# A hybrid attention network ending in a 32-expert routed feed-forward layer

A Trainium2 kernel in Tile, and a series of changes to it. Each change is traced through the code, then its result is given.

The kernel runs two blocks of token mixers and then a mixture of 32 experts. In most dense products a float32 weight is split into a high and a low part in `whi`/`wlo` pairs, and several matmuls accumulate into one PSUM tile. In `experts`, one loop interleaves the gate-up products of expert `e + 1` with the activation and down products of expert `e` and with `scatter` for expert `e - 1`. Its weight chunks pass through a ring of eleven `raw` slots, and counters in Python decide when a load or a split may be issued. Tile adds the semaphores and grants the slots, and around `experts` `tc.manual_schedule` keeps TensorE, ScalarE and VectorE in the written order.

## The inputs

The reference program's inputs, by name, type and shape:

~~~text
x: float32 [1, 256, 1024]
meta_tokens: float32 [16, 1024]
norm_gains: float32 [2, 6, 1024]
w_ffn_in: float32 [2, 2, 1024, 5632]
w_ffn_out: float32 [2, 2, 2816, 1024]
gla_w_in: float32 [1, 1024, 3088]
gla_w_gate: float32 [1, 16, 512]
gla_b_gate: float32 [1, 512]
gla_norm: float32 [1, 256]
gla_w_out: float32 [1, 1024, 1024]
kv_norm: float32 [1024]
w_kv: float32 [1024, 512]
swa_w_q: float32 [1, 1024, 1024]
swa_sinks: float32 [1, 16]
swa_w_out: float32 [1, 1024, 1024]
w_in_2: float32 [1, 1024, 5632]
b_in_2: float32 [1, 5632]
lb_logits_2: float32 [2, 512]
hg_norm_g_2: float32 [1, 512]
rel_bias_2: float32 [32, 8]
w_proj_a_2: float32 [1, 512, 1024]
w_proj_b_2: float32 [1, 512, 1024]
w_out_2: float32 [1, 1024, 1024]
ln1_g_2: float32 [1, 1024]
ln1_b_2: float32 [1, 1024]
w_group_2: float32 [1, 1024, 4]
b_group_2: float32 [1, 4]
w_expert_2: float32 [1, 1024, 32]
b_expert_2: float32 [1, 32]
w_gate_up_2: float32 [1, 32, 1024, 1024]
w_down_2: float32 [1, 32, 512, 1024]
ln2_g_2: float32 [1, 1024]
ln2_b_2: float32 [1, 1024]
~~~

## The kernel

This version passes the check below. Parts that the changes do not touch are left out, as marked.

~~~python
import math
from contextlib import ExitStack, contextmanager
import numpy as np
import concourse.bass as bass
import concourse.tile as tile
from concourse import mybir
F32 = mybir.dt.float32
F32R = mybir.dt.float32r
AF = mybir.ActivationFunctionType
ALU = mybir.AluOpType
AX = mybir.AxisListType.X
PSUM = bass.MemoryType.PSUM
P = 128
D = 1024
KT = D // P
NM = 16
S = 256
L = NM + S
DFF = 2816
NF = DFF // P
EPS = 1e-6
CH = 2048
HALF = 1024
NEG = -1e30
NE = 32
CAP = 64
ALPHA = 2.0 ** 0.25
CUTS = ((0, NM), (NM, P), (NM + P, P))
NATIVE_GU = (1,)
NATIVE_DN = ()
RAW2 = 6
WHL2 = 1
SCATTER = {2: (0, 0), 4: (0, 1), 8: (1, 0), 9: (1, 1)}
XQ = 12
GATHER = {
    (0, 5): (0,), (0, 6): (1,), (1, 5): (2,), (2, 5): (3,),
    (3, 4): (4,), (3, 5): (5,), (3, 6): (6,), (3, 7): (7,),
}
class Weights:
    def __init__(self, raw, n):
        self.raw, self.n, self.parts = raw, n, {}
    def __call__(self, c, n):
        hi, lo = self.parts[c // HALF]
        c %= HALF
        return hi[:, c : c + n], lo[:, c : c + n]
class Net:
    def __init__(self, nc, tc, A, ctx):
        self.nc, self.tc, self.A, self.ctx = nc, tc, A, ctx
        self.V, self.TT = nc.vector, nc.vector.tensor_tensor
        self.stt, self.act = nc.vector.scalar_tensor_tensor, nc.scalar.activation
        self.mmul = nc.tensor.matmul
        self.c = {}
        pool = lambda name, bufs: ctx.enter_context(tc.tile_pool(name=name, bufs=bufs))
        self.const = pool("const", 1)
        self.raw = pool("raw", 5)
        self.whl = pool("whl", 4)
        self.yp = pool("yp", 1)
        self.rings, self.pairs, self.turn, self.half = [self.raw], [self.whl], 0, 0
    @contextmanager
    def dense_pools(self):
        with ExitStack() as st:
            pool = lambda **k: st.enter_context(self.tc.tile_pool(**k))
            self.xp = pool(name="xp", bufs=1)
            self.h = self.xp.tile([P, KT, L], F32, name="h")
            self.tmp = pool(name="tmp", bufs=2)
            self.pmm = pool(name="pmm", bufs=5, space=PSUM)
            self.pax = pool(name="pax", bufs=3, space=PSUM)
            self.xh = self.xp.tile([P, KT, L], F32R, name="xh")
            self.xl = self.xp.tile([P, KT, L], F32R, name="xl")
            yield
    def consts(self, pool, names):
        for k in names:
            ap = self.A[k]
            shape = list(ap.shape)
            if k.startswith("mask_b"):
                n = shape[1] * shape[2]
                raw = self.raw.tile([P, CH], F32, tag="raw", name="raw_mask")[:, :n]
                self.nc.gpsimd.dma_start(raw, ap)
                t = pool.tile(shape, mybir.dt.uint8, name="c_" + k)
                self.V.tensor_copy(t, raw.rearrange("p (l t) -> p l t", t=P))
            else:
                t = pool.tile(shape, F32, name="c_" + k)
                self.nc.gpsimd.dma_start(t, ap)
            self.c[k] = t
    def mm(self, name="mm"):
        return self.pmm.tile([P, 512], F32, tag="mm", name=name)
    def ax(self, name="ax"):
        return self.pax.tile([P, 512], F32, tag="ax", name=name)
    def t(self, n, bufs=7):
        return self.tmp.tile([P, L], F32, tag="t", name="t", bufs=bufs)[:, :n]
    def work(self, n, tag):
        return self.tmp.tile([P, L], F32, tag=tag, name=tag)[:, :n]
    def ln_exp(self, after):
        with self.tc.issue_after(after.ins):
            self.nc.scalar.preload_act_table_set("natural_log_exp_and_others")
    def split(self, hi, lo, src):
        self.nc.scalar.copy(hi, src)
        self.TT(lo, src, hi.bitcast(F32), op=ALU.subtract)
    def load(self, ap, n=CH, start=True):
        ring = self.rings[self.turn % len(self.rings)]
        self.turn += 1
        raw = ring.tile([P, CH], F32, tag="raw", name="raw")
        if start:
            self.nc.sync.dma_start(raw[:, :n], ap)
        return Weights(raw, n)
    def split_weights(self, w, native=()):
        for i, c in enumerate(range(0, w.n, HALF)):
# ... lines 108 to 112 left out
            hi = ring.tile([P, HALF], F32R, tag="whi", name="whi")
            lo = ring.tile([P, HALF], F32R, tag="wlo", name="wlo")
# ... lines 115 to 117 left out
    def weights(self, ap, n, native=()):
        return self.split_weights(self.load(ap, n), native)
    def mm3(self, ps, w, x, start, stop):
        self.mmul(ps, w[0], x[0], start=start, stop=False)
        self.mmul(ps, w[0], x[1], start=False, stop=False)
        self.mmul(ps, w[1], x[0], start=False, stop=stop)
# ... lines 124 to 138 left out
    def square(self, src, T):
        sq = self.t(T)
        self.act(sq, src, AF.Square)
        return sq
    def add_sq(self, acc, src, T, first):
        if first:
            self.act(acc, src, AF.Square)
        else:
            sq = self.square(src, T)
            self.TT(acc, acc, sq, op=ALU.add)
    def linear(self, get, nk, ntile, x, T, evac, lead=False, first=None):
        ps = {}
        def step(w, i, m, k):
            if k == 0:
                ps[m] = self.mm()[:, :T]
            xk = (x[0][:, k, :T], x[1][:, k, :T])
            self.mm3(ps[m], w((k * 2 + i) * P, P), xk, k == 0, k == nk - 1)
            if k == nk - 1:
                if first and m == 0:
                    first()
                evac(m, ps[m])
# ... lines 160 to 186 left out
    def split_x(self, j, k, T):
        src = self.h[:, k, L - T :]
        hi, lo = self.xh[:, k, :T], self.xl[:, k, :T]
        if j is None:
            self.split(hi, lo, src)
            return
        g = self.gains[:, j, k : k + 1]
        self.act(hi, src, AF.Copy, scale=g)
        self.stt(lo, src, g, hi.bitcast(F32), op0=ALU.mult, op1=ALU.subtract)
    def sum_sq(self, T):
        acc = self.work(T, "acc")
        for k in range(KT):
            self.add_sq(acc, self.h[:, k, L - T :], T, k == 0)
        return acc
    def rstd_h(self, T, tag="rstd"):
        return self.rstd([self.sum_sq(T)], T, D, self.eps6, tag)
    def enter(self, j, T):
        for k in range(KT):
            self.split_x(j, k, T)
# ... lines 206 to 209 left out
        def evac(m, ps):
            if m < KT - 1:
                self.add_sq(acc, ps, T, m == 0)
            else:
                last.append(self.square(ps, T))
            ins = self.nc.scalar.copy(y[:, m, :T], ps)
            if m == KT - 3:
                self.ln_exp(ins)
# ... lines 218 to 240 left out
    def ffn(self, T, layer, which, nxt, nT, r=None, between=None):
# ... lines 242 to 245 left out
        R = [r]
        def first():
            R[0] = self.rstd_h(T) if r is None else r
        with self.tc.tile_pool(name="ffn", bufs=1) as fp:
            fhi = fp.tile([P, NF, T], F32R, name="fhi")
            flo = fp.tile([P, NF, T], F32R, name="flo")
# ... lines 252 to 265 left out
            def get(c):
                if idx == 0 and c < 2:
                    return self.split_weights(self.early[c])
                return self.weights(A["w_ffn_in"][idx, c], CH)
# ... lines 270 to 275 left out
    def by_token(self, v, vM, vA, c0):
        pv = self.ax("pv")
        for n, (t0, tn) in enumerate(CUTS):
            self.nc.tensor.transpose(
                pv[:tn, n * P : n * P + P], v[:, t0 : t0 + tn], self.c["ident"]
            )
        self.nc.scalar.copy(vM[:, c0 : c0 + P], pv[:NM, :P])
        self.V.tensor_copy(
            vA[:, :, c0 : c0 + P], pv[:, P : 3 * P].rearrange("p (n c) -> p n c", n=2)
        )
    def gla(self):
# ... lines 287 to 289 left out
        R = []
        with self.tc.tile_pool(name="gla", bufs=1) as gp:
            sr = gp.tile([P, 8, T], F32, name="sr")
            for hd in range(4):
                qk = gp.tile([P, 2, T], F32, tag="qk", name="qk", bufs=2)
                vM = gp.tile([NM, 256], F32, tag="vM", name="vM", bufs=2)
                vA = gp.tile([P, 2, 256], F32, tag="vA", name="vA", bufs=2)
                def evac(m, ps):
                    if m < 2:
                        self.TT(qk[:, m], ps, R[0], op=ALU.mult)
                    else:
                        v = self.t(T)
                        self.TT(v, ps, R[0], op=ALU.mult)
                        self.by_token(v, vM, vA, (m - 2) * P)
# ... lines 304 to 309 left out
            def evac_r(m, ps):
                t = self.t(T)
                self.TT(t, ps, R[0], op=ALU.mult)
                self.act(sr[:, m], t, AF.Silu)
# ... lines 314 to 320 left out
    def gla_decay(self, gp, x, r):
        T = L
        wlr = self.raw.tile([P, CH], F32, tag="raw", name="wlr")[:, : KT * NM]
        self.nc.sync.dma_start(wlr, self.A["gla_w_lr"])
        lh = gp.tile([P, KT * NM], F32R, name="lh")
        ll = gp.tile([P, KT * NM], F32R, name="ll")
# ... lines 327 to 332 left out
        lr = gp.tile([NM + 1, T], F32, name="lr")
# ... lines 334 to 336 left out
        for n, (t0, tn) in enumerate(CUTS):
            z = self.ax("z")[:tn]
            self.mmul(z, lr[:, t0 : t0 + tn], self.c["gla_gate"], start=True, stop=True)
            a = gp.tile([P, 512], F32, tag="gabs", name="gabs", bufs=2)[:tn]
# ... lines 341 to 343 left out
            g = gp.tile([P, 512], F32, name=f"gk{n}")[:tn]
# ... lines 345 to 347 left out
    def gla_head(self, gp, hd, q, k, vM, vA, gk, ot):
        T, TT, stt, mmul, V = L, self.TT, self.stt, self.mmul, self.V
        hs = slice(hd * P, hd * P + P)
        w = lambda n, name: gp.tile([P, n], F32, tag=name, name=name, bufs=2)
# ... lines 352 to 361 left out
        def ex(o, i, c, s):
            bias = (ref if s < 0 else neg)[:, c : c + 1]
            self.act(o, i, AF.Exp, bias=bias, scale=s)
# ... lines 365 to 413 left out
    def rope(self, dsts, src, T, cos, sin):
        ps = self.ax("ps_rope")[:, :T]
        self.mmul(ps, self.c["rot"], src, start=True, stop=True)
        a = self.t(T)
        self.TT(a, ps, sin, op=ALU.mult)
        b = self.t(T)
        self.TT(b, src, cos, op=ALU.mult)
        for rows, dst in dsts:
            self.TT(dst, a[rows], b[rows], op=ALU.add)
    def shared_kv(self):
        T = L
        self.kz = self.blk.tile([P, 2, 2, L], F32, name="kz")
        self.vA = self.blk.tile([P, 2, 2 * P], F32, name="kvA")
        self.vM = self.blk.tile([NM, 2 * P], F32, name="kvM")
        self.nc.gpsimd.memset(self.kz, 0.0)
        R = []
        def evac(m, ps):
            t = self.t(T)
            self.TT(t, ps, R[0], op=ALU.mult)
            if m < 2:
                halves = [(slice(0, 64), 0), (slice(64, P), 1)]
                dst = [(rows, self.kz[rows, m, z]) for rows, z in halves]
                self.rope(dst, t, T, self.c["cos"], self.c["sin"])
            else:
                self.by_token(t, self.vM, self.vA, (m - 2) * P)
# ... lines 439 to 442 left out
    def swa(self):
        nc, A, T = self.nc, self.A, S
        x = (self.xh, self.xl)
        R = []
        with self.tc.tile_pool(name="swa", bufs=1) as sp:
            q = sp.tile([P, 8, T], F32, name="sq")
            oh = sp.tile([P, 8, T], F32R, name="oh")
            ol = sp.tile([P, 8, T], F32R, name="ol")
# ... lines 451 to 453 left out
            def attend(u):
                self.swa_values(sp, po, oh, ol, *u)
            for p2 in range(2):
                def evac(m, ps):
                    t = self.t(T)
                    self.TT(t, ps, R[0], op=ALU.mult)
                    dst = [(slice(0, P), q[:, p2 * 4 + m])]
                    self.rope(dst, t, T, self.c["cos_q"], self.c["sin_q"])
# ... lines 462 to 470 left out
    def swa_scores(self, sp, q, p2, n, jj):
        nk = NM + (n + 1) * P
        mask = self.c["mask_swa%d" % n]
        s = sp.tile([P, 2, 2, L], F32, tag="ss", name="ss", bufs=3)
        st = sp.tile([P, 4, 4], F32, tag="sst", name="sst", bufs=3)
# ... lines 476 to 523 left out
    def swa_values(self, sp, po, oh, ol, p2, n, jj, s):
# ... lines 525 to 527 left out
        for i, (k0, kn) in enumerate(cuts):
# ... lines 529 to 535 left out
            st = sp.tile([P, 512], F32, tag="st", name="st", bufs=3)
# ... lines 537 to 551 left out
    def first_block(self):
        with self.tc.tile_pool(name="blk1", bufs=1) as self.blk:
# ... lines 554 to 565 left out
    def second_block_consts(self):
        self.consts(self.blk, [
            "b_in", "lb", "hg_norm",
        ])
        self.consts(self.attc, ["b_tok", "flip", "mask_b2"])
        self.consts(self.const, ["w_router", "b_router", "descend", "before", "iota"])
        lv = self.raw.tile([P, CH], F32, tag="raw", name="lv")[:, : 9 * P]
        self.nc.gpsimd.dma_start(lv, self.A["levels"])
        self.c["levels"] = self.attc.tile([P, 9 * P], F32R, name="levels")
        self.nc.scalar.copy(self.c["levels"], lv)
        self.wr = self.rel_bias_tiles()
    def rel_bias_tiles(self):
        nc = self.nc
        rb = self.attc.tile([33, 8], F32, name="rb")
        nc.vector.memset(rb, NEG)
        nc.gpsimd.dma_start(rb[:32], self.A["rel_bias"])
        hot = self.raw.tile([P, CH], F32, tag="raw", name="hot")[:33, :384]
# ... lines 583 to 585 left out
        val = self.raw.tile([P, CH], F32, tag="raw", name="val")[:8, :384]
        nc.vector.tensor_copy(val, ps)
        scr = self.dram.tile([8, 384], F32, name="rb_scr")
        nc.gpsimd.dma_start(scr, val)
        wr = self.attc.tile([P, CH], F32, name="wr")
# ... lines 591 to 593 left out
    def rel_bias_flip(self, wr):
        nc = self.nc
        self.wt = self.attc.tile([P, 8, 256], F32, name="wt")
        wt = self.wt.rearrange("p h c -> p (h c)")
        for i in range(4):
            sl = slice(i * 512, i * 512 + 512)
            pf = self.ax("pf")
            nc.tensor.matmul(pf, self.c["flip"], wr[:, sl], start=True, stop=True)
            nc.vector.tensor_copy(wt[:, sl], pf)
    def lower_bound(self):
        V, TT, C = self.V, self.TT, self.c
        new = lambda n, name: self.blk.tile([P] + n, F32, name=name)
# ... lines 606 to 616 left out
    def mixers(self, right):
        nc, A, T = self.nc, self.A, S
        V, TT, stt, act, mmul = self.V, self.TT, self.stt, self.act, self.mmul
        C = self.c
        x = (self.xh, self.xl)
        bias = C["b_in"]
        nbias = self.blk.tile([P, 4], F32, name="nbias")
        V.tensor_scalar(nbias, bias[:, 4:8], -1.0, None, op0=ALU.mult)
        lb, oml = self.lower_bound()
        with self.tc.tile_pool(name="mix", bufs=1) as mp:
            def t_(n, name, dt=F32, tag=None):
                return mp.tile([P] + n, dt, tag=tag or name, name=name)
            q, k = t_([4, T], "hq"), t_([4, T], "hk")
            vv, qk = t_([2, 2, 512], "vv"), t_([8, T], "qk")
            vi, mv = vv[:, 0], vv[:, 1]
# ... lines 632 to 634 left out
            def silu(dst, src, b):
                s = self.t(T)
                act(s, src, AF.Sigmoid, bias=b)
                stt(dst, src, b, s, op0=ALU.add, op1=ALU.mult)
            def evac(m, ps):
                b = bias[:, m : m + 1]
                if m < 4:
                    silu(q[:, m], ps, b)
                elif m < 8:
                    i = m - 4
                    s, n, f = self.t(T), self.t(T), self.t(T)
                    act(s, ps, AF.Sigmoid, bias=b)
                    act(n, ps, AF.Sigmoid, bias=nbias[:, i : i + 1], scale=-1.0)
                    V.tensor_scalar(k[:, i], n, oml[:, i : i + 1], None, op0=ALU.mult)
                    act(f, s, AF.Ln, bias=lb[:, i : i + 1], scale=oml[:, i : i + 1])
                    pt = self.ax("plf")[:, : 2 * P]
# ... lines 651 to 655 left out
                    self.split(lfh[:, :, cs], lfl[:, :, cs], pv)
                elif m < 12:
                    act(sg[:, m - 8], ps, AF.Identity, bias=b)
                elif m < 16:
                    V.tensor_scalar(mq[:, m - 12], ps, b, 0.125, op0=ALU.add, op1=ALU.mult)
                elif m < 20:
                    V.tensor_scalar(mk[:, m - 16], ps, b, None, op0=ALU.add)
                else:
                    act(ga[:, m - 20, :T], ps, AF.Identity, bias=b)
            def lin(m0, m1, lead=False):
                get = lambda c: self.weights(A["w_in_2"][m0 // 2 + c], CH)
                ev = lambda m, ps: evac(m0 + m, ps)
                self.linear(get, KT, m1 - m0, x, T, ev, lead)
            def tok(dst, j):
                bb = C["b_tok"][:, j * 512 : j * 512 + 512]
                ev = lambda n, ps: TT(dst[:, n], ps, bb, op=ALU.add)
                self.linear_tok(A["w_tok_2"][j], x, ev)
            lin(4, 8, lead=True)
            lin(0, 4)
            ap = right.enter_context(self.tc.tile_pool(name="att", bufs=1, side="right"))
            at = ap.tile([P, 4, 3, P], F32, name="hat")
# ... lines 677 to 687 left out
            sg, ho = go[:, :4], go[:, 4:]
            oah, oal = t_([4, T], "oah", F32R, "hq"), t_([4, T], "oal", F32R, "hk")
            lin(8, 12)
            self.hgrn_out(at, vi, sg, ho, oah, oal)
            right.close()
            raw2 = self.tc.tile_pool(name="raw2", bufs=RAW2, side="right")
            self.raw2 = self.ctx.enter_context(raw2)
            ch, cl = t_([KT, T], "ch", F32R, "qk"), t_([KT, T], "cl", F32R, "vv")
            for c in range(4):
                wg = self.weights(A["w_in_2"][14 + c], CH)
                w = self.weights(A["w_proj"][c], CH)
                for i in range(2):
# ... lines 700 to 717 left out
                    TT(a, a, b, op=ALU.add)
                    self.split(ch[:, m], cl[:, m], a)
            ln1 = [t_([D], "ln1", tag=tag) for tag in ("hq", "hk")]
            for i in range(2):
                nc.gpsimd.dma_start(ln1[i], A["ln1"][:, i])
            z = [[self.mm("z00"), self.mm("z01")], [self.mm("z10"), self.ax("z11")]]
            def product(w, n, kk):
                ts = slice(n * P, n * P + P)
                for j in range(2):
                    wh, wl = w(kk % 2 * D + j * 512, 512)
                    mmul(z[n][j], ch[:, kk, ts], wh, start=kk == 0, stop=False)
                    mmul(z[n][j], cl[:, kk, ts], wh, start=False, stop=False)
                    mmul(z[n][j], ch[:, kk, ts], wl, start=False, stop=kk == KT - 1)
            for c in range(2):
                w = self.weights(A["w_out_2"][c], CH)
                for i in range(4):
                    product(w, i % 2, 2 * c + i // 2)
            for n in range(2):
                for kk in range(KT):
                    zk = z[n][kk // 4][:, kk % 4 * P : kk % 4 * P + P]
                    hk = self.h[:, kk, NM + n * P : NM + n * P + P]
                    mmul(zk, hk, self.scaled, start=False, stop=False)
            ws = [self.weights(A["w_out_2"][c], CH) for c in (2, 3)]
            for n in range(2):
                for kk in range(4, KT):
                    product(ws[kk // 2 - 2], n, kk)
            return self.layer_norm_route(z, ln1)
    def hgrn_scores(self, mp, at, hp, q, k, lfh, lfl):
        T = S
        V, TT, mmul, C = self.V, self.TT, self.mmul, self.c
        LV = C["levels"]
        hs = slice(2 * hp, 2 * hp + 2)
        for lv in range(9):
            if lv % 2 == 0 and lv < 8:
                exps = mp.tile([P, 2, 2, T], F32, tag="hex", name="hex", bufs=3)
                for i in range(2):
                    hc = slice((2 * hp + i) * P, (2 * hp + i) * P + P)
                    pe = self.ax("pe")
                    for n in range(2):
                        parts = ((0, lv + 1, 2),)
                        if lv == 0 and n == 0:
                            parts = ((0, 0, 1), (1, 2, 1))
                        for c, c0, cn in parts:
                            cols = LV[:, c0 * P : (c0 + cn) * P]
                            po = pe[:, (2 * n + c) * P : (2 * n + c + cn) * P]
                            mmul(po, lfh[:, n, hc], cols, start=True, stop=False)
                            mmul(po, lfl[:, n, hc], cols, start=False, stop=True)
                    self.act(
                        exps[:, :, i].rearrange("p l (n t) -> p n l t", n=2),
# ... lines 767 to 787 left out
            for i in range(2):
                for n in range(2):
                    ts = slice(n * P, n * P + P)
                    a = e[:, i, ts] if lv < 8 else k[:, 2 * hp + i, ts]
                    c = e[:, i, ts] if lv < 8 else q[:, 2 * hp + i, ts]
                    o = (2 * i + n) * P
                    mmul(ps[:, o : o + P], a, c, start=True, stop=True)
# ... lines 795 to 798 left out
    def hgrn_out(self, at, vi, sg, o, oh, ol):
        T = S
        for hd in range(4):
            hs = slice(hd * P, hd * P + P)
            po = self.ax("pho")[:, :T]
            a = at[:, hd]
            self.mmul(po, vi[:, 0, hs], a[:, :2], start=True, stop=False)
            self.mmul(po[:, P:], vi[:, 1, hs], a[:, 2], start=False, stop=True)
            r = self.rstd([self.square(po, T)], T, P, self.eps5, tag="rstd2")
            g = self.c["hg_norm"][:, hd : hd + 1]
            self.stt(o[:, hd], po, g, r, op0=ALU.mult, op1=ALU.mult)
        for hd in range(4):
            s = self.t(T)
# ... lines 812 to 816 left out
    def moba(self, mp, q, k, v, oh, ol):
        T = S
        V, mmul = self.V, self.mmul
        cols = (slice(0, P), slice(P, 3 * P))
        def scores(hd):
            hp, rows = hd // 2, slice(hd % 2 * 64, hd % 2 * 64 + 64)
            ps = self.ax("pms")
            both = mp.tile([P, 2, 512], F32, tag="hex", name="ms", bufs=3)
            s = both[:, 0, : 3 * P]
            st = mp.tile([P, 4], F32, tag="mst", name="mst", bufs=3)
            for n, cs in enumerate(cols):
# ... lines 828 to 830 left out
                V.tensor_tensor_reduce(
# ... lines 832 to 837 left out
                    op1=ALU.max,
                    accum_out=st[:, n : n + 1],
                )
            V.tensor_scalar(st[:, :2], st[:, :2], -1.0, None, op0=ALU.mult)
            for n, cs in enumerate(cols):
                m, d = st[:, n : n + 1], st[:, 2 + n : 3 + n]
                self.act(s[:, cs], s[:, cs], AF.Exp, bias=m, accum_out=d)
            V.reciprocal(st[:, 2:], st[:, 2:])
            for n, cs in enumerate(cols):
                V.tensor_scalar(s[:, cs], s[:, cs], st[:, 2 + n : 3 + n], None, op0=ALU.mult)
            return s, both[:, 1, : 3 * P]
        po = {}
        def values(hd, s, pT):
            hp, rows = hd // 2, slice(hd % 2 * 64, hd % 2 * 64 + 64)
            if hd % 2 == 0:
# ... lines 853 to 868 left out
    def layer_stats(self, pool, src):
        bs = pool.tile([P, 2, 6], F32, tag="bs", name="bs", bufs=2)
        for j in range(2):
            self.V.bn_stats(bs[:, j], src[j])
        mv = pool.tile([P, 2], F32, tag="mv", name="mv", bufs=2)
        self.V.bn_aggr(mv, bs)
        sd = pool.tile([P, 1], F32, tag="sd", name="sd", bufs=2)
        self.act(sd, mv[:, 1:2], AF.Sqrt, bias=self.eps5)
        self.V.reciprocal(sd, sd)
        return mv[:, 0:1], sd
    def normalise(self, dst, src, mean, r, g, b):
        self.stt(dst, src, mean, g, op0=ALU.subtract, op1=ALU.mult)
        self.stt(dst, dst, r, b, op0=ALU.mult, op1=ALU.add)
    def layer_norm_route(self, z, ln1):
        xt = self.yp.tile([P, 2, D], F32, tag="y", name="xt")
        xf = self.h
        with self.tc.tile_pool(name="rt", bufs=1, side="right") as rt:
# ... lines 886 to 906 left out
    def route(self, rt, pl):
# ... lines 908 to 910 left out
        C = self.c
        t_ = lambda n, name: rt.tile([P, 2] + n, F32, name=name)
# ... lines 913 to 917 left out
        def first_max(src, n, name):
            m = t_([1], name + "m")
            V.reduce_max(m, src, axis=AX)
            oh = t_([n], name + "o")
            TT(oh, src, bc(m, n), op=ALU.is_ge)
            i = t_([1], name + "i")
            order = C["descend"][:, :n].rearrange("p (o n) -> p o n", o=1)
            TT(oh, oh, order.broadcast_to([P, 2, n]), op=ALU.mult)
            V.reduce_max(i, oh, axis=AX)
            TT(oh, oh, bc(i, n), op=ALU.is_ge)
            return m, oh
# ... lines 929 to 941 left out
        small = lambda name, shape, dt=F32: self.const.tile([P] + shape, dt, name=name)
# ... lines 943 to 959 left out
        cm = rt.tile([P, 1], F32, name="cm")
# ... lines 961 to 980 left out
    def pm(self, name):
        return self.pm_pool.tile([P, 512], F32, tag="pm", name=name)
    def moe(self, xt, rank, wgt, ci, out):
        nc, tc = self.nc, self.tc
        with ExitStack() as st:
            pool = lambda **k: st.enter_context(tc.tile_pool(reuse_waits="tile", **k))
            mo = pool(name="moe", bufs=1)
            self.rings, self.turn = [self.raw2] * RAW2 + [self.raw] * 5, 0
            self.pairs, self.half = [self.whl] * 4, 0
            pacc = pool(name="pacc", bufs=1, space=PSUM)
            self.pgu = pool(name="pgu", bufs=2, space=PSUM)
            self.pm_pool = pool(name="pm", bufs=2, space=PSUM)
            xth = mo.tile([P, 2, D], F32R, name="xth")
            xtl = mo.tile([P, 2, D], F32R, name="xtl")
            ln2 = mo.tile([P, 2, D], F32, name="ln2")
            nc.gpsimd.dma_start(ln2, self.A["ln2"])
            acc = [
                [pacc.tile([P, 512], F32, name=f"acc{n}{j}") for j in range(2)]
# ... lines 999 to 1001 left out
            ET = mybir.EngineType
            engines = {ET.PE, ET.Activation, ET.DVE}
            with tc.tile_pool(**ml) as ml, tc.manual_schedule(engines=engines):
                self.experts(ml, xt, xth, xtl, rank, wgt, acc)
            rv = nc.values_load(ci[0:1, 0:1])
            with tc.If(rv > CAP):
                self.overflow(xth, xtl, rank, wgt, acc)
            self.layer_norm_out(ln2, acc, out)
    def experts(self, ml, xt, xth, xtl, rank, wgt, acc):
        nc, A, C = self.nc, self.A, self.c
        V, TT, stt, mmul, act = self.V, self.TT, self.stt, self.mmul, self.act
        tile_ = lambda shape, tag, bufs=1, dt=F32: ml.tile(
# ... lines 1014 to 1017 left out
        sch, scl = (ml.tile([P, P], F32R, name=name) for name in ("sch", "scl"))
        self.split(sch, scl, self.scaled)
        fold = ml.tile([P, CAP], F32, name="fold")
        TT(fold, C["ident"][:, :CAP], C["ident"][:, CAP:], op=ALU.add)
        pieces = []
        for e in range(NE + 1):
            if e < NE:
                pieces += [("gu", e, k) for k in range(KT)]
            if e:
# ... lines 1027 to 1029 left out
        def loads():
            ring = len(self.rings)
            while len(chunks) < nchunk and (
                len(chunks) < ring or left[len(chunks) - ring] == 0
            ):
                kind, e, k = pieces[2 * len(chunks)]
                src = A["w_gu"] if kind == "gu" else A["w_dn"]
                chunks.append(self.load(src[e, k // 2]))
        def native(i):
            kind, _, k = pieces[i]
            return k in (NATIVE_GU if kind == "gu" else NATIVE_DN)
        def splits():
            while done["split"] < len(pieces) and done["live"] < len(self.pairs):
                i = done["split"]
                done["split"] += 1
                if native(i):
                    continue
                ring = self.pairs[self.half % len(self.pairs)]
                self.half += 1
                hi = ring.tile([P, HALF], F32R, tag="whi", name="whi")
                lo = ring.tile([P, HALF], F32R, tag="wlo", name="wlo")
                w = chunks[i // 2]
                self.split(hi, lo, w.raw[:, i % 2 * D : i % 2 * D + D])
                w.parts[i % 2] = (hi, lo)
                done["live"] += 1
                left[i // 2] -= 1
                loads()
        def product(i, pss, xs, first, last):
            w = chunks[i // 2]
            for j in range(2):
                sl = slice(j * 512, j * 512 + 512)
                if native(i):
                    wj = w.raw[:, i % 2 * D + j * 512 : i % 2 * D + j * 512 + 512]
                    mmul(pss[j], xs.bitcast(F32), wj, start=first, stop=last)
                else:
                    hi, lo = w.parts[i % 2]
                    mmul(pss[j], xs, hi[:, sl], start=first, stop=False)
                    mmul(pss[j], xs, lo[:, sl], start=False, stop=last)
            if native(i):
                left[i // 2] -= 1
            else:
                done["live"] -= 1
            loads()
        G, xq = {}, {}
        def one_hot(q):
            es = slice(4 * q, 4 * q + 4)
            G[q] = tile_([P, 2, 4, 2, CAP], "G", 2, F32R)
            io = C["iota"].rearrange("p (o c) -> p o c", o=1).broadcast_to([P, 4, CAP])
            for z in range(2):
                for n in range(2):
                    col = rank[:, n, es].rearrange("p (e o) -> p e o", o=1)
                    col = col.broadcast_to([P, 4, CAP])
                    TT(G[q][:, n, :, z], io, col, op=ALU.is_equal)
        def gather(q, k):
            ps = self.pm("pg")
            for z, src in enumerate((xth, xtl)):
                for n in range(2):
                    pz = ps[:, z * 256 : z * 256 + 256]
                    xk = src[:, n, k * P : k * P + P]
                    mmul(pz, xk, G[q][:, n, :, 0], start=n == 0, stop=n == 1)
            return ps
        def gathered(q, k, ps, copy):
            xq[q, k] = tile_([P, 4, 2, CAP], "xq", XQ, F32R)
            copy(xq[q, k], ps.rearrange("p (z e c) -> p e z c", z=2, e=4))
        def gate_up(i, e, k, pss):
            xs = xq[e // 4, k][:, e % 4].rearrange("p z c -> p (z c)")
            product(i, pss, xs, k == 0, k == KT - 1)
        def copy_sums(pss):
            gs = tile_([P, 2, 512], "gs")
            for j in range(2):
                nc.scalar.copy(gs[:, j], pss[j])
            return gs
        def turn(ps, gs, j):
            for k in range(4):
                po = ps[:, (4 * j + k) * CAP : (4 * j + k + 1) * CAP]
                mmul(po, gs[:, j, k * P : k * P + P], fold, start=True, stop=True)
        def hidden(ps):
            sl = tile_([P, 4 * CAP], "sl")
            act(sl, ps[:, : 4 * CAP], AF.Silu)
            hid = tile_([P, 4 * CAP], "hid")
            TT(hid, sl, ps[:, 4 * CAP :], op=ALU.mult)
            return hid
        def hidden_split(hid):
            hT = tile_([P, 4, 2, CAP], "hT", 1, F32R)
            hv = hid.rearrange("p (k c) -> p k c", k=4)
            self.split(hT[:, :, 0], hT[:, :, 1], hv)
            return hT
        def slots(e):
            ps = self.pm("psT")
            ge = [
                G[e // 4][:, n, e % 4].rearrange("p z c -> p (z c)").bitcast(F32)
                for n in range(2)
            ]
            for n in range(2):
                nc.tensor.transpose(ps[:, n * P : n * P + P], ge[n], C["ident"])
            pw = ps[:, 2 * P : 2 * P + 1]
            for n in range(2):
                mmul(pw, ge[n], wgt[:, n, e : e + 1], start=n == 0, stop=n == 1)
            return ps
        def slots_copy(ps):
            sT = tile_([P, 2 * P], "sT", 2, F32R)
            nc.scalar.copy(sT, ps[:, : 2 * P])
            ws = tile_([P, 1], "ws")
            V.tensor_copy(ws, ps[:, 2 * P : 2 * P + 1])
            return sT, ws
        def down(i, k, py, hT):
            product(i, py, hT[:, k].rearrange("p z c -> p (z c)"), k == 0, k == 3)
        def weighted(py, ws):
            y = self.yp.tile([P, 2, 2, 512], F32R, tag="y", name="ye")
            for j in range(2):
                act(y[:, 0, j], py[j], AF.Copy, scale=ws)
                yh = y[:, 0, j].bitcast(F32)
                stt(y[:, 1, j], py[j], ws, yh, op0=ALU.mult, op1=ALU.subtract)
            return y
        def scatter(e, sT, y, n, j):
            st = sT[:, n * P : n * P + P]
            last = e == NE - 1
            mmul(acc[n][j], st, y[:, 0, j], start=False, stop=False)
            mmul(acc[n][j], st, y[:, 1, j], start=False, stop=last)
        loads()
        splits()
        one_hot(0)
        for n in range(2):
            for j in range(2):
                cs = slice(j * 512, j * 512 + 512)
                for i, (s, x) in enumerate(((sch, xth), (sch, xtl), (scl, xth))):
                    mmul(acc[n][j], s, x[:, n, cs], start=i == 0, stop=False)
        pend = {}
        for k in range(2):
            pend[k] = gather(0, k)
        gs = prev = new = None
        i = 0
        for e in range(-1, NE):
            nxt = e + 1
            q, x = divmod(nxt, 4)
            if nxt < NE:
                pss = [self.pgu.tile([P, 512], F32, tag="gu", name="gu") for _ in range(2)]
            for k in range(KT):
                if e < 0:
                    gathered(0, k, pend.pop(k), V.tensor_copy if k % 2 else nc.scalar.copy)
                if nxt < NE:
                    gate_up(i, nxt, k, pss)
                    i += 1
                if e < 0 and k + 2 < KT:
                    pend[k + 2] = gather(0, k + 2)
                for gq, gk, ps in pend.pop("gather", ()):
                    gathered(gq, gk, ps, nc.scalar.copy)
                if k == 3 and x == 0 and q + 1 < NE // 4:
                    one_hot(q + 1)
                if e >= 0:
                    if k == 1:
                        ph = self.pm("pht")
                        turn(ph, gs, 0)
                    elif k == 2:
                        turn(ph, gs, 1)
                    elif k == 3:
                        hid = hidden(ph)
                        pT = slots(e)
                    elif k == 4:
                        hT = hidden_split(hid)
                        new = slots_copy(pT)
                if e > 0 and k in SCATTER:
                    scatter(e - 1, *prev, *SCATTER[k])
                if q + 1 < NE // 4:
                    for gk in GATHER.get((x, k), ()):
                        pend.setdefault("gather", []).append((q + 1, gk, gather(q + 1, gk)))
                if k < KT - 1:
                    splits()
            for gq, gk, ps in pend.pop("gather", ()):
                gathered(gq, gk, ps, nc.scalar.copy)
            if nxt < NE:
                gs = copy_sums(pss)
            splits()
            if e >= 0:
                py = [self.pm("py") for _ in range(2)]
                for k in range(4):
                    down(i, k, py, hT)
                    i += 1
                    if e > 0 and KT + k in SCATTER:
                        scatter(e - 1, *prev, *SCATTER[KT + k])
                    if k < 3:
                        splits()
                prev = (new[0], weighted(py, new[1]))
                splits()
        for n in range(2):
            for j in range(2):
                scatter(NE - 1, *prev, n, j)
    def layer_norm_out(self, ln2, acc, out):
        with self.tc.tile_pool(name="ln", bufs=1) as ln:
            for n in range(2):
                mean, r = self.layer_stats(ln, acc[n])
                v = ln.tile([P, D], F32, tag="v", name="v", bufs=2)
                for j in range(2):
                    cs = slice(j * 512, j * 512 + 512)
                    self.normalise(v[:, cs], acc[n][j], mean, r, ln2[:, 0, cs], ln2[:, 1, cs])
                    self.nc.sync.dma_start(out[n * P : n * P + P, cs], v[:, cs])
    def overflow(self, xth, xtl, rank, wgt, acc):
        nc, A, C = self.nc, self.A, self.c
        V, TT = nc.vector, nc.vector.tensor_tensor
        mmul = nc.tensor.matmul
        with ExitStack() as st:
            pool = lambda **k: st.enter_context(self.tc.tile_pool(**k))
            ov = pool(name="ov", bufs=1)
            dr = pool(name="ovd", bufs=1, space=bass.MemoryType.DRAM)
            over = ov.tile([P, 2, NE], F32, name="over")
            V.tensor_scalar(over, rank, CAP - 0.5, None, op0=ALU.is_ge)
            TT(over, over, wgt, op=ALU.mult)
            wT = ov.tile([NE, S], F32, name="wT")
            ps = self.pm("pw")
            for n in range(2):
                nc.tensor.transpose(ps[:NE, n * P : n * P + P], over[:, n], C["ident"])
            V.tensor_copy(wT, ps[:NE, :S])
            scr = dr.tile([NE, S], F32, name="w_scr")
            nc.sync.dma_start(scr, wT)
            x1 = ov.tile([P, KT, S], F32, name="x1")
            for k in range(KT):
                ps = self.pm("ox")[:, :S]
                for n in range(2):
                    for z, src in enumerate((xth, xtl)):
# ... lines 1249 to 1252 left out
            ya = ov.tile([P, KT, S], F32, name="ya")
            V.memset(ya, 0.0)
            with self.tc.For_i(0, NE, 1) as e:
                wb = ov.tile([P, S], F32, name="wb")
                row = scr[bass.ds(e, 1), :]
                nc.sync.dma_start(wb, row.broadcast_to([P, S]))
                hid = ov.tile([P, 4, S], F32, name="ohid")
                hacc = ov.tile([P, 8, S], F32, name="hacc")
                V.memset(hacc, 0.0)
                for c in range(4):
                    w = self.raw.tile([P, CH], F32, tag="raw", name="ow")
                    nc.sync.dma_start(w, A["w_gu"][bass.ds(e, 1), c].rearrange("o p n -> (o p) n"))
                    for m in range(8):
                        ps = self.pm("og")[:, :S]
                        for kk in range(2):
                            mmul(
# ... lines 1269 to 1275 left out
                for m in range(4):
                    nc.scalar.activation(hid[:, m], hacc[:, m], AF.Silu)
                    TT(hid[:, m], hid[:, m], hacc[:, 4 + m], op=ALU.mult)
                    TT(hid[:, m], hid[:, m], wb, op=ALU.mult)
                for c in range(2):
                    w = self.raw.tile([P, CH], F32, tag="raw", name="ow")
                    nc.sync.dma_start(w, A["w_dn"][bass.ds(e, 1), c].rearrange("o p n -> (o p) n"))
                    for m in range(8):
                        ps = self.pm("od")[:, :S]
                        for kk in range(2):
                            mmul(
                                ps,
                                w[:, kk * D + m * P : kk * D + m * P + P],
                                hid[:, 2 * c + kk],
                                start=kk == 0,
                                stop=kk == 1,
                            )
                        TT(ya[:, m], ya[:, m], ps, op=ALU.add)
            for n in range(2):
                for j in range(2):
                    ps = self.pm("ot")
                    for k in range(4):
                        src = ya[:, j * 4 + k, n * P : n * P + P]
                        nc.tensor.transpose(ps[:, k * P : k * P + P], src, C["ident"])
                    t = ov.tile([P, 512], F32, name="ot")
                    V.tensor_copy(t, ps)
                    TT(acc[n][j], acc[n][j], t, op=ALU.add)
    def setup(self):
        nc = self.nc
        new = lambda shape, name: self.const.tile(shape, F32, name=name)
        self.consts(self.const, ["gains", "ident"])
        w_in = self.A["w_ffn_in"]
        self.early = [self.load(w_in[0, c], start=False) for c in range(2)]
        def start(k, n, half=None):
            nc.sync.dma_start(self.h[:, k : k + n], self.A["h0"][:, k : k + n])
            for c in range(0 if half is None else 2):
                sl = slice(half * HALF, half * HALF + HALF)
                nc.sync.dma_start(self.early[c].raw[:, sl], w_in[0, c, :, sl])
# ... lines 1314 to 1316 left out
        self.gains = self.c["gains"]
        self.half_gains = new([P, 13, KT], "half_gains")
        nc.scalar.mul(self.half_gains, self.gains, 0.5)
        self.ones = new([P, P], "ones")
        nc.vector.memset(self.ones, 1.0)
        self.eps6 = new([P, 1], "eps6")
        nc.vector.memset(self.eps6, EPS)
        self.eps5 = new([P, 1], "eps5")
        nc.vector.memset(self.eps5, 1e-5)
        self.mhalf_eps = {id(self.eps6): -0.5 * EPS, id(self.eps5): -0.5e-5}
        self.y = self.yp.tile([P, KT, L], F32, tag="y", name="y")
        self.scaled = new([P, P], "scaled")
        nc.vector.tensor_scalar(self.scaled, self.c["ident"], ALPHA, None, op0=ALU.mult)
def kmajor(w, cols):
    K, M = w.shape
    return np.ascontiguousarray(
        w.reshape(K // P, P, M // cols, cols).transpose(2, 1, 0, 3)
    ).reshape(M // cols, P, K // P * cols)
# ... lines 1335 to 1447 left out
def build(nc, A, out):
    with tile.TileContext(nc) as tc, ExitStack() as ctx:
        net = Net(nc, tc, A, ctx)
        with net.dense_pools():
            net.setup()
            net.first_block()
            dram = tc.tile_pool(name="dram", bufs=1, space=bass.MemoryType.DRAM)
            right = ExitStack()
            with tc.tile_pool(name="blk2", bufs=1) as net.blk, dram as net.dram:
                attc = tc.tile_pool(name="attc", bufs=1, side="right")
# ... lines 1458 to 1461 left out
def kernel(**inputs):
# ... lines 1463 to 1466 left out
    for name, a in layouts(inputs).items():
        arrays["in_" + name] = a
        A[name] = nc.dram_tensor(
            "in_" + name, a.shape, mybir.dt.from_np(a.dtype), kind="ExternalInput"
        ).ap()
    out = nc.dram_tensor("out_0_dram", (S, D), F32, kind="ExternalOutput").ap()
# ... lines 1473 to 1476 left out
~~~

## The check

Each version is built for the chip and then run in the instruction-level simulator with its race detector on. The run must end, and the outputs must be finite and agree with the reference within bounds. A version can fail by a data race (a PSUM bank conflict among them), a semaphore race, a deadlock, NaN or inf, wrong values, a read of memory that it has not written, or a refusal by the build. The simulator fills memory that was never written with NaN and refuses most reads of bytes that still belong to an earlier tile. Tile gives a tile its slot at its first write; tiles of one tag take their slots in the order in which the code first writes them, while other ready work may be reordered; a deadlock over slots is found when the kernel is built.

## Change 1, to the kernel above

~~~diff
--- before.py
+++ after.py
@@ -26,11 +26,9 @@
 CAP = 64
 ALPHA = 2.0 ** 0.25
 CUTS = ((0, NM), (NM, P), (NM + P, P))
-NATIVE_GU = (1,)
+NATIVE_GU = (5,)
 NATIVE_DN = ()
 RAW2 = 6
-WHL2 = 1
-SCATTER = {2: (0, 0), 4: (0, 1), 8: (1, 0), 9: (1, 1)}
 XQ = 12
 GATHER = {
     (0, 5): (0,), (0, 6): (1,), (1, 5): (2,), (2, 5): (3,),
@@ -1070,6 +1068,7 @@
             else:
                 done["live"] -= 1
             loads()
+            splits()
         G, xq = {}, {}
         def one_hot(q):
             es = slice(4 * q, 4 * q + 4)
@@ -1099,10 +1098,13 @@
             for j in range(2):
                 nc.scalar.copy(gs[:, j], pss[j])
             return gs
-        def turn(ps, gs, j):
-            for k in range(4):
-                po = ps[:, (4 * j + k) * CAP : (4 * j + k + 1) * CAP]
-                mmul(po, gs[:, j, k * P : k * P + P], fold, start=True, stop=True)
+        def turn(gs):
+            ps = self.pm("pht")
+            for j in range(2):
+                for k in range(4):
+                    po = ps[:, (4 * j + k) * CAP : (4 * j + k + 1) * CAP]
+                    mmul(po, gs[:, j, k * P : k * P + P], fold, start=True, stop=True)
+            return ps
         def hidden(ps):
             sl = tile_([P, 4 * CAP], "sl")
             act(sl, ps[:, : 4 * CAP], AF.Silu)
@@ -1127,7 +1129,7 @@
                 mmul(pw, ge[n], wgt[:, n, e : e + 1], start=n == 0, stop=n == 1)
             return ps
         def slots_copy(ps):
-            sT = tile_([P, 2 * P], "sT", 2, F32R)
+            sT = tile_([P, 2 * P], "sT", 1, F32R)
             nc.scalar.copy(sT, ps[:, : 2 * P])
             ws = tile_([P, 1], "ws")
             V.tensor_copy(ws, ps[:, 2 * P : 2 * P + 1])
@@ -1141,11 +1143,17 @@
                 yh = y[:, 0, j].bitcast(F32)
                 stt(y[:, 1, j], py[j], ws, yh, op0=ALU.mult, op1=ALU.subtract)
             return y
-        def scatter(e, sT, y, n, j):
-            st = sT[:, n * P : n * P + P]
-            last = e == NE - 1
-            mmul(acc[n][j], st, y[:, 0, j], start=False, stop=False)
-            mmul(acc[n][j], st, y[:, 1, j], start=False, stop=last)
+        def scatter(e, sT, y):
+            for n in range(2):
+                for j in range(2):
+                    for z in range(2):
+                        mmul(
+                            acc[n][j],
+                            sT[:, n * P : n * P + P],
+                            y[:, z, j],
+                            start=False,
+                            stop=e == NE - 1 and z == 1,
+                        )
         loads()
         splits()
         one_hot(0)
@@ -1157,7 +1165,7 @@
         pend = {}
         for k in range(2):
             pend[k] = gather(0, k)
-        gs = prev = new = None
+        gs = sT = ws = y = None
         i = 0
         for e in range(-1, NE):
             nxt = e + 1
@@ -1178,42 +1186,30 @@
                     one_hot(q + 1)
                 if e >= 0:
                     if k == 1:
-                        ph = self.pm("pht")
-                        turn(ph, gs, 0)
+                        ph = turn(gs)
                     elif k == 2:
-                        turn(ph, gs, 1)
+                        hid = hidden(ph)
+                        if e:
+                            scatter(e - 1, sT, y)
                     elif k == 3:
-                        hid = hidden(ph)
+                        hT = hidden_split(hid)
                         pT = slots(e)
                     elif k == 4:
-                        hT = hidden_split(hid)
-                        new = slots_copy(pT)
-                if e > 0 and k in SCATTER:
-                    scatter(e - 1, *prev, *SCATTER[k])
+                        sT, ws = slots_copy(pT)
                 if q + 1 < NE // 4:
                     for gk in GATHER.get((x, k), ()):
                         pend.setdefault("gather", []).append((q + 1, gk, gather(q + 1, gk)))
-                if k < KT - 1:
-                    splits()
             for gq, gk, ps in pend.pop("gather", ()):
                 gathered(gq, gk, ps, nc.scalar.copy)
             if nxt < NE:
                 gs = copy_sums(pss)
-            splits()
             if e >= 0:
                 py = [self.pm("py") for _ in range(2)]
                 for k in range(4):
                     down(i, k, py, hT)
                     i += 1
-                    if e > 0 and KT + k in SCATTER:
-                        scatter(e - 1, *prev, *SCATTER[KT + k])
-                    if k < 3:
-                        splits()
-                prev = (new[0], weighted(py, new[1]))
-                splits()
-        for n in range(2):
-            for j in range(2):
-                scatter(NE - 1, *prev, n, j)
+                y = weighted(py, ws)
+        scatter(NE - 1, sT, y)
     def layer_norm_out(self, ln2, acc, out):
         with self.tc.tile_pool(name="ln", bufs=1) as ln:
             for n in range(2):
~~~

The change sets `NATIVE_GU` to `(5,)`, calls `splits` from `product`, merges the `turn` calls, runs each expert's `scatter` as one block at `k == 2`, and gives `sT` one slot. Two things are to be checked: whether every `scatter` read of `sT` and `y` precedes their rewriting by `slots_copy` and `weighted`, and whether each `splits` call finds its chunk loaded and a `whi`/`wlo` pair whose last reader is already issued.

In iteration `e`, `scatter(e - 1, sT, y)` issues eight matmuls at `k == 2`. The names still hold expert `e - 1`'s tiles there, because `sT, ws = slots_copy(pT)` runs at `k == 4` and `y = weighted(py, ws)` after the four `down` calls. The closing `scatter(NE - 1, sT, y)` reads the last pair. Tags `sT` and `y` have one slot each, and each rewrite waits for its slot on matmuls already issued. Those matmuls need the previous iteration's `weighted`, which is earlier still, so no circle forms.

`splits` takes a pair only while `done["live"] < len(self.pairs)`, which is 4, and `product` lowers `live` after its matmuls. Splits and products follow one order, so the pair taken belonged to a piece already multiplied.

One native piece per expert, `k == 5`, lets the splitter run at most five pieces ahead. Chunk `c` follows chunk `c - 11`, whose pieces lie over twenty behind. Both are then split or, if native, multiplied, and each decrement of `left` is followed by `loads()`. The chunk is present.

Verdict: it passes the check.

Result: the version passed the check.

## Change 2, to the kernel above

~~~diff
--- before.py
+++ after.py
@@ -1127,7 +1127,7 @@
                 mmul(pw, ge[n], wgt[:, n, e : e + 1], start=n == 0, stop=n == 1)
             return ps
         def slots_copy(ps):
-            sT = tile_([P, 2 * P], "sT", 2, F32R)
+            sT = tile_([P, 2 * P], "sT", 1, F32R)
             nc.scalar.copy(sT, ps[:, : 2 * P])
             ws = tile_([P, 1], "ws")
             V.tensor_copy(ws, ps[:, 2 * P : 2 * P + 1])
~~~

The change lowers the buffer count of the tag `sT` in `slots_copy` from two to one, leaving the loop and the `SCATTER` positions as they are. Two things are to be checked: whether every `scatter` matmul on one expert's `sT` is issued before `slots_copy` first writes the next expert's `sT`, and whether the release of that slot depends on no matmul that itself needs work queued behind the copy.

`SCATTER` places the calls for expert `e - 1` at steps 2 and 4 of the gate-up loop and, as 8 and 9, after the first two `down` calls. `new = slots_copy(pT)` stands at `k == 4`, ahead of that step's `scatter`. At `e == 0` the slot is free. At `e == 1`, `nc.scalar.copy(sT, ps[:, : 2 * P])` asks for the only slot while three of the four calls on expert 0's `sT` are still to come.

The last two calls stand on TensorE behind `down(i, 0, ...)`, and `tc.manual_schedule(engines=engines)` keeps the written order there and on ScalarE. The `splits()` ending `k == 3` fills the four pairs with gate-up pieces 4 to 7. The first `w_dn` piece is split at the end of `k == 4`, so its `hi` copy queues behind the waiting `sT` copy.

The circle closes: the `sT` copy waits for `scatter`, `scatter` for `down`, `down` for the split, and the split for the `sT` copy. With splitting stopped, all eleven `raw` slots stay held and later loads wait too.

Verdict: it deadlocks.

Result: the version deadlocked.

~~~text
DeadlockException: Deadlock detected!
Tile sT_15436 (needed by I-15437, InstTensorCopy from kernel.py::1131) is waiting for a slot of tag 'sT' (without tag= or offset=, a tile's tag is its name) of pool 'ml' (bufs=1); all of that tag's slots are held by sT_15288.
Tile raw_15459 (needed by I-15460, InstDMACopy from kernel.py::104) is waiting for a slot of tag 'raw' (without tag= or offset=, a tile's tag is its name) of pool 'raw2' (bufs=6); all of that tag's slots are held by raw_15158, raw_15239, raw_15241, raw_15387, raw_15389, raw_15427.
Tile raw_15541 (needed by I-15542, InstDMACopy from kernel.py::104) is waiting for a slot of tag 'raw' (without tag= or offset=, a tile's tag is its name) of pool 'raw' (bufs=5); all of that tag's slots are held by raw_15243, raw_15279, raw_15309, raw_15332, raw_15385.
[cut]
~~~

## Change 3, to the kernel above

~~~diff
--- before.py
+++ after.py
@@ -1177,16 +1177,17 @@
                 if k == 3 and x == 0 and q + 1 < NE // 4:
                     one_hot(q + 1)
                 if e >= 0:
-                    if k == 1:
+                    if k == 0:
                         ph = self.pm("pht")
                         turn(ph, gs, 0)
+                    elif k == 1:
+                        turn(ph, gs, 1)
                     elif k == 2:
-                        turn(ph, gs, 1)
+                        hid = hidden(ph)
                     elif k == 3:
-                        hid = hidden(ph)
+                        hT = hidden_split(hid)
                         pT = slots(e)
                     elif k == 4:
-                        hT = hidden_split(hid)
                         new = slots_copy(pT)
                 if e > 0 and k in SCATTER:
                     scatter(e - 1, *prev, *SCATTER[k])
~~~

The change moves the two `turn` calls to `k == 0` and `k == 1`, `hidden` to `k == 2` and `hidden_split` to `k == 3`, each one step earlier. Two things are to be checked: whether the `pm` slots of the previous `py` are released by `weighted` without needing tensor work behind `turn(ph, gs, 0)`, and whether the last `down` reads of `hT` precede its rewriting by `hidden_split`.

The `pm` pool has two slots, and both hold `py` when iteration `e - 1` ends. Their last readers are the `act` and `stt` calls of `weighted(py, new[1])`. Those need the four `down` products, `ws` from `k == 4`, and the single `y` slot. That slot's holder is read by `scatter(e - 2, ...)` at steps 2, 4, 8 and 9 of iteration `e - 1`. All of this is issued before `weighted`, hence before `gate_up` and `turn(ph, gs, 0)` of iteration `e`. At `e == 0` the slots come from gathers already copied by `gathered`. `gs` was written by `copy_sums` before the `down` calls.

Tag `hT` has one slot. Its readers are the four `down(i, k, py, hT)` calls of iteration `e - 1`, all issued before the new loop over `k`; `hidden_split` rewrites it at `k == 3`. Its input `hid` comes from `hidden(ph)` at `k == 2`, after both halves of `ph` are filled at steps 0 and 1. `slots(e)` at `k == 3` follows `hidden`, so a `pm` slot is available.

Verdict: it passes the check.

Result: the version passed the check.

## Change 4, on top of change 1

~~~diff
--- before.py
+++ after.py
@@ -730,11 +730,6 @@
                 w = self.weights(A["w_out_2"][c], CH)
                 for i in range(4):
                     product(w, i % 2, 2 * c + i // 2)
-            for n in range(2):
-                for kk in range(KT):
-                    zk = z[n][kk // 4][:, kk % 4 * P : kk % 4 * P + P]
-                    hk = self.h[:, kk, NM + n * P : NM + n * P + P]
-                    mmul(zk, hk, self.scaled, start=False, stop=False)
             ws = [self.weights(A["w_out_2"][c], CH) for c in (2, 3)]
             for n in range(2):
                 for kk in range(4, KT):
~~~

The change deletes from `mixers` the matmuls that accumulate `self.h` times `self.scaled` into the `z` tiles between the two halves of the `w_out_2` products. Two things are to be checked: whether the `ALPHA`-scaled residual from `self.h` still reaches the values that `layer_norm_route` normalises, and whether the remaining `product` calls form one complete accumulation, from `kk == 0` to `KT - 1`, in each `z` tile.

`self.scaled` is `self.c["ident"]` times `ALPHA`, that is 2 to the power 0.25, about 1.19. The deleted loop multiplies each 128 by 128 block of `self.h`, at token offset `NM + n * P`, by this matrix, which turns it to token rows and adds it to `z[n][kk // 4]`. Its sixteen matmuls cover 256 tokens by 1024 features. In the version it starts from, `layer_norm_route(z, ln1)` therefore receives the projection plus the scaled residual. That function is unchanged, `xf = self.h` included, so nothing in it makes up for the missing term. The residual no longer reaches `z`.

The remaining calls give `kk` 0 to 3 from the first loop over `c` and 4 to 7 from `product(ws[kk // 2 - 2], n, kk)`. Each of the four `z` tiles gets 24 matmuls, with `start` at `kk == 0` and `stop` at `kk == KT - 1`. The accumulation is complete and its sums are finite, but they hold the projection alone. The normalisation, the routing and the experts then work on different numbers for every token.

Verdict: it gives wrong values.

Result: the version gave wrong values.

~~~text
output 0 (1, 256, 1024): relative error 1.106e+00 (under 2e-2 is asked for); farthest at (0, 28, 75): -3.8961877822875977 for 2.2349469661712646
~~~

## Change 5, on top of change 1

~~~diff
--- before.py
+++ after.py
@@ -723,7 +723,7 @@
                 ts = slice(n * P, n * P + P)
                 for j in range(2):
                     wh, wl = w(kk % 2 * D + j * 512, 512)
-                    mmul(z[n][j], ch[:, kk, ts], wh, start=kk == 0, stop=False)
+                    mmul(z[n][j], ch[:, kk, ts], wh, start=False, stop=False)
                     mmul(z[n][j], cl[:, kk, ts], wh, start=False, stop=False)
                     mmul(z[n][j], ch[:, kk, ts], wl, start=False, stop=kk == KT - 1)
             for c in range(2):
~~~

The change passes `start=False` in place of `start=kk == 0` to the first matmul of `product` in `mixers`, so no matmul into the `z` tiles sets the start flag. Two things are to be checked: whether the written-bits of all four `z` banks are clear when their first `ch` matmul runs, and whether nothing left there by earlier `pmm` and `pax` tiles can enter the sums.

`z` takes three tiles from `self.mm` and one from `self.ax`. Tag `mm` has five slots, and `linear` draws a tile for every output with `ps[m] = self.mm()[:, :T]`; `lin(4, 8, lead=True)`, `lin(0, 4)` and `lin(8, 12)` alone draw twelve. The matmuls of those tiles set written-bits in the banks. The Trainium skill, "PSUM — Partial Sum Buffer", states that only TensorE changes the bits and that a matmul without the first-matmul flag adds wherever a bit is set. The bits are not clear when `z` begins.

The first call is `product(w, 0, 0)`. Its first `ch` matmul goes to `z[0][0]`, the tile named `z00`, and is also that tile's first write. With `start=False` it has to read what it adds to. Between the creation of `z` and this matmul only `self.weights` runs, which is not given `z`. The bytes read are those of an earlier `mm` tile, and the simulator refuses that read. A chip would be harmed as well: old sums would be added to the projection.

Verdict: it reads memory that it has not written, or goes out of bounds.

Result: the version read memory that it had not written, or went out of bounds.

~~~text
RuntimeError: Attempt to read data for psum tensor z00_14693 (id: 488) accessed memory that's potentially conflicting with
  - pab_14515 (line 84, 
~~~
